# A change to a kernel

A Trainium2 kernel in raw Bass. Each change is traced through the code before it is run; then its result is given, and at the end why.

## The inputs

From the reference program:

~~~python
D_MODEL = 1024
BATCH = 1
SEQ = 1024
DEPTH = 1
DEC_BATCH = 8
DEC_SEQ = 8
PAST_LEN = 2048
PAGE_SIZE = 128
HEAD_DIM = 64
N_RWKV_HEADS = 8
RWKV_WIDTH = N_RWKV_HEADS * HEAD_DIM
N_Q_HEADS = 8
N_KV_HEADS = 2
GROUP = N_Q_HEADS // N_KV_HEADS
ATT_WIDTH = N_Q_HEADS * HEAD_DIM
KV_WIDTH = N_KV_HEADS * HEAD_DIM
MIX_WIDTH = RWKV_WIDTH + ATT_WIDTH
DECAY_LORA = 64
AAA_LORA = 64
GATE_LORA = 128
RWKV_COLS = 3 * RWKV_WIDTH + DECAY_LORA + AAA_LORA + GATE_LORA
IN_COLS = RWKV_COLS + ATT_WIDTH + 2 * KV_WIDTH
RWKV_SPLITS = (RWKV_WIDTH, 2 * RWKV_WIDTH, 3 * RWKV_WIDTH,
               3 * RWKV_WIDTH + DECAY_LORA, 3 * RWKV_WIDTH + DECAY_LORA + AAA_LORA)
WINDOW = 128
ROPE_THETA = 500000.0
ROPE_DIM = HEAD_DIM // 4
D_FF = 2816
N_ADA = 9
NORM_EPS = 1e-5
LNX_EPS = 64e-5
NEG_INF = -1e30
kernel_name = 'hymba_rwkv7_swa_sink_macaron_adaln_step'
~~~

The reference program's inputs, by name, type and shape:

~~~text
x_prompt: float32 [1, 1024, 1024]
x_sample: float32 [8, 8, 1024]
c_prompt: float32 [1, 1024]
c_sample: float32 [8, 1024]
state_wkv: float32 [1, 8, 8, 64, 64]
state_shift: float32 [1, 8, 1792]
cache_k: float32 [1, 8, 128, 2, 64]
cache_v: float32 [1, 8, 128, 2, 64]
w_ada: float32 [1, 1024, 9216]
b_ada: float32 [1, 9216]
norm_ffn1: float32 [1, 1024]
ffn1_w_gu: float32 [1, 1024, 5632]
ffn1_w_down: float32 [1, 2816, 1024]
norm_mix: float32 [1, 1024]
w_in: float32 [1, 1024, 2560]
mu_shift: float32 [1, 1792]
rwkv_w0: float32 [1, 512]
rwkv_w2: float32 [1, 64, 512]
rwkv_a0: float32 [1, 512]
rwkv_a2: float32 [1, 64, 512]
rwkv_g2: float32 [1, 128, 512]
rwkv_k_k: float32 [1, 512]
rwkv_k_a: float32 [1, 512]
rwkv_r_k: float32 [1, 8, 64]
ln_x_w: float32 [1, 512]
ln_x_b: float32 [1, 512]
attn_sinks: float32 [1, 8]
w_out: float32 [1, 1024, 1024]
norm_ffn2: float32 [1, 1024]
ffn2_w_gu: float32 [1, 1024, 5632]
ffn2_w_down: float32 [1, 2816, 1024]
norm_final: float32 [1024]
~~~

## The kernel

This version passes the check below. Parts that the changes do not touch are left out, as marked.

~~~python
from contextlib import ExitStack
import numpy as np
import concourse.bass as bass
from concourse import mybir
F32 = mybir.dt.float32
F32R = mybir.dt.float32r
ALU = mybir.AluOpType
ACT = mybir.ActivationFunctionType
AX = mybir.AxisListType
P = 128
D = 1024
KD = D // P
NP_TOK = 1024
NSEQ = 8
TSEQ = 8
NS_TOK = NSEQ * TSEQ
T = NP_TOK + NS_TOK
D_FF = 2816
# ... lines 19 to 27 left out
TILES = [(0, 368), (368, 368), (736, 352)]
TW = 368
NT = len(TILES)
# ... lines 31 to 50 left out
WT_AT = HL_AT + KD * TB
ACT_AT = WT_AT + 64 * KB
TMP_AT = ACT_AT + 4 * TB
END = 229368
SLOT = 1472
# ... lines 56 to 60 left out
def make_constants():
# ... lines 62 to 73 left out
    before, upto = lo[:, None] < lc[None, :], lo[:, None] <= lc[None, :]
# ... lines 75 to 119 left out
class Core:
    def __init__(self, nc, dram, ctx):
        self.nc, self.dram, self.ctx = nc, dram, ctx
        self.phase_sems = []
        self.psum = [ctx.enter_context(nc.psum_tensor(f"bank{i}", [P, 512], F32)) for i in range(8)]
# ... lines 125 to 148 left out
        self.last = self.at("last", KEPT_AT + 1536, [P, 9, UC])
# ... lines 150 to 163 left out
    def sem(self, name):
        sem = self.nc.alloc_semaphore(name)
        self.phase_sems.append(sem)
        return sem
# ... lines 168 to 177 left out
def per_seq(ap):
    return ap.rearrange("p (s t) -> p s t", t=TSEQ)
def over_tokens(ap):
    return ap.unsqueeze(2).broadcast_to([P, NSEQ, TSEQ])
class Ada:
    def __init__(self, k, name, buffers, bank):
        self.k, self.bank = k, k.psum[bank]
# ... lines 185 to 192 left out
    def product(self, pe, q, b, count):
        pe.wait_ge(self.loaded[b], 16 * count)
        for h in range(2):
            for j in range(4):
                ins = pe.matmul(self.bank[32 * j:32 * j + 32, 0:256], self.k.cT[:, 2 * q + h, :],
                                self.buffers[b][:, h, 256 * j:256 * j + 256], start=(q == 0 and h == 0),
                                stop=(q == 3 and h == 1))
        ins.then_inc(self.used, 1)
# ... lines 201 to 225 left out
class Norm:
    def __init__(self, k, name, i_shift, bank, sq_at, t_at, root_at):
        self.k, self.i_shift = k, i_shift
        self.bank = k.psum[bank:bank + NT]
# ... lines 230 to 240 left out
    def squares(self, act, t, j, after=None):
        a, n = TILES[t]
        if t >= 1:
            act.wait_ge(self.sq_used, 2 * t + j - 1)
        if after is not None:
            act.wait_ge(after, 2 * t + j + 1)
        act.activation(self.sq[j][:, :, 0:n], self.k.x[:, 4 * j:4 * j + 4, a:a + n], ACT.Square).then_inc(self.sq_done, 1)
# ... lines 248 to 290 left out
    def scaled(self, dve, t, inverse_next):
        for c in range(KD):
            self.step(dve, t, c)
            if c == 4 and inverse_next:
                self.inverse(dve, t + 1)
        if t == NT - 1:
            self.samples(dve)
    def low(self, dve, t, c, done):
        a, n = self.spans(t)
        dve.wait_ge(self.hi_done, KD * t + c + 1)
        dve.scalar_tensor_tensor(self.k.hl[:, c, a:a + n], self.t[c % 4][:, 0:n], self.k.mod(self.i_shift, c),
                                 self.k.hh[:, c, a:a + n].bitcast(F32), ALU.add, ALU.subtract).then_inc(done, 1)
# ... lines 303 to 364 left out
def three_passes(pe, out, pairs):
    last = len(pairs) - 1
    for n, (wh, wl, rh, rl) in enumerate(pairs):
        pe.matmul(out, wh, rh, start=(n == 0), stop=False)
        pe.matmul(out, wh, rl, start=False, stop=False)
        ins = pe.matmul(out, wl, rh, start=False, stop=(n == last))
    return ins
def add_gated(dve, k, i_gate, c, tile, bank, scratch):
    a, n = TILES[tile]
    np_ = min(n, NP_TOK - a)
    if isinstance(c, int):
        x, gate = k.x[:, c, :], k.mods[:, i_gate * KD + c, :]
    else:
        x = k.x[:, bass.ds(c, 1), :].rearrange("p o n -> p (o n)")
        gate = k.mods[:, bass.ds(c + i_gate * KD, 1), :].rearrange("p o s -> p (o s)")
    ins = dve.scalar_tensor_tensor(x[:, a:a + np_], bank[:, 0:np_], gate[:, 0:1], x[:, a:a + np_], ALU.mult, ALU.add)
    if np_ < n:
        ins = dve.tensor_tensor(per_seq(scratch), per_seq(bank[:, np_:n]), over_tokens(gate[:, 1:9]), ALU.mult)
# ... lines 383 to 385 left out
class Inputs:
# ... lines 387 to 397 left out
        self.x_turned, self.x_low, self.x_high = (k.sem(n) for n in ("x_turned", "x_low", "x_high"))
# ... lines 399 to 470 left out
    def act(self, act):
        k, norm = self.k, self.norm
        def evac(j):
            n = self.tokens(j)
            act.wait_ge(self.x_turned, j + 1)
            act.copy(k.x[:, 0:4, P * j:P * j + n], k.psum[2 * (j % 2)][:, 0:4 * n].rearrange("p (c t) -> p c t", t=n)
                     ).then_inc(self.x_low, 1)
        def squares(t):
            act.wait_ge(self.x_low, 3 * t + 3)
            norm.squares(act, t, 0)
            act.wait_ge(self.x_high, 3 * t + 3)
            norm.squares(act, t, 1)
# ... lines 483 to 496 left out
    def dve(self, dve):
        k, norm, ada = self.k, self.norm, self.ada
        def evac(j):
            n = self.tokens(j)
            dve.wait_ge(self.x_turned, j + 1)
            dve.tensor_copy(k.x[:, 4:8, P * j:P * j + n], k.psum[2 * (j % 2) + 1][:, 0:4 * n].rearrange("p (c t) -> p c t", t=n)
                            ).then_inc(self.x_high, 1)
# ... lines 504 to 523 left out
OUT_WHOLE = 5
OUT_ORDER = [(n, t) for n in range(OUT_WHOLE) for t in range(NT)] + [(n, t) for t in range(NT) for n in range(OUT_WHOLE, KD)]
class OutWeights:
    SPLITS = (43520, 51712, 28 * KB, 59904)
    def __init__(self, k):
        self.w = k.dram["w_out"][0]
        self.first = k.at("w_out_first", X_AT + 18 * TB, [P, KD, P])
# ... lines 531 to 534 left out
        self.hi_done, self.lo_done = k.sem("w_out_hi_done"), k.sem("w_out_lo_done")
# ... lines 536 to 543 left out
SH = 272
S_TILES = [(SH * t, SH) for t in range(4)]
KH = KD // 2
BLK_W = KH * P
BLK_X = KH * SH
# ... lines 549 to 557 stand in the diff
SNAP_AT = XHI_AT + 7 * 4 * BLK_X
TMP0_AT = SNAP_AT + 5 * 4 * SH
ROOT_AT = TMP0_AT + 4 * BLK_W
SLOT0_AT = WT_AT
SLOT1_HI_AT = SLOT0_AT + 2 * 7 * 4 * BLK_W
SCRATCH_AT = SLOT1_HI_AT + 7 * 4 * BLK_W
# ... lines 564 to 571 left out
def after(eng, sem, n):
    if not isinstance(n, int) or n > 0:
        eng.wait_ge(sem, n)
class BlockNorm:
    W = SH // 4
    def __init__(self, k, name, i_shift, t0, mean_at, spread_banks, sq, roots):
# ... lines 578 to 580 left out
        self.sq_done, self.sq_used, self.root_done, self.inv_done, self.spread_mm, self.xhat_done, self.h_done, self.smp_done = (
            k.sem(f"{name}_{n}") for n in ("sq_done", "sq_used", "root_done", "inv_done", "spread_mm", "xhat_done", "h_done",
                                           "smp_done"))
    def mean(self, t):
        bank, col = self.mean_at[t - self.t0]
        return bank[:, col:col + self.W]
    def squares(self, act, t, j):
        a, n = S_TILES[t]
        q = 2 * (t - self.t0) + j
        after(act, self.sq_used, q - len(self.sq) + 1)
        act.activation(self.sq[q % len(self.sq)][:].rearrange("p (c n) -> p c n", c=KH), self.k.x[:, KH * j:KH * j + KH, a:a + n],
                       ACT.Square).then_inc(self.sq_done, 1)
    def means(self, pe, t, j):
        q, w = 2 * (t - self.t0) + j, self.W
        bank, col = self.mean_at[t - self.t0]
# ... lines 596 to 608 left out
    def spread(self, pe, t, bank=None):
        w = self.W
        bank = bank or self.spread_banks[t - self.t0]
# ... lines 612 to 619 left out
    def shifted(self, act, t, c, out, n_before):
        n = min(SH, NP_TOK - S_TILES[t][0])
        act.wait_ge(self.xhat_done, n_before + 1)
        act.activation(out[:, 0:n], out[:, 0:n], ACT.Identity, scale=self.k.mod(self.i_shift + 1, c),
                       bias=self.k.mod(self.i_shift, c)).then_inc(self.h_done, 1)
    def samples(self, dve, j, block):
        mods, n = self.k.mods, NP_TOK - S_TILES[3][0]
        view = block.rearrange("p (c n) -> p c n", c=KH)[:, :, n:SH].rearrange("p c (s t) -> p c s t", t=TSEQ)
        def over(i):
            return mods[:, i * KD + KH * j:i * KD + KH * j + KH, 1:9].unsqueeze(3).broadcast_to([P, KH, NSEQ, TSEQ])
        dve.drain()
# ... lines 631 to 645 stand in the diff
    SETS = [3, 2, 3, 2, 0, 1, 2, 0, 1, 2]
    EARLY = 4
    LAST = 7
    def __init__(self, k):
        self.k = k
        self.weight = k.at("y_weight", B12_AT, [P, D])
        rows = [k.at(f"y_rows{j}", SLOT0_AT + 4096 * (j - self.EARLY), [P, KD, P]) for j in range(self.EARLY, len(self.TOKENS))]
        self.rows = [k.x[:, :, a:a + n] for a, n in self.TOKENS[:self.EARLY]] + [r[:] for r in rows]
        self.sums = k.at("y_sums", SUMS_AT, [P, len(self.TOKENS), 4])
        self.weight_in, self.x_final, self.turned, self.squared, self.root_done, self.inv_done, self.half_done, self.half_scaled, self.act_scaled, self.rows_done, self.y_out = (
            k.sem(f"y_{n}") for n in ("weight_in", "x_final", "turned", "squared", "root_done", "inv_done", "half_done", "half_scaled", "act_scaled", "rows_done", "y_out"))
    def bank(self, j, h):
        return self.k.psum[(0, 2, 6, 4)[self.SETS[j]] + h][0:self.TOKENS[j][1], :].rearrange("p (c n) -> p c n", n=P)
# ... lines 659 to 662 left out
    def weight_of(self, j, h):
        return self.weight[0:self.TOKENS[j][1], D // 2 * h:D // 2 * h + D // 2].rearrange("p (c n) -> p c n", n=P)
    def turn(self, pe, j, chunks):
        a, n = self.TOKENS[j]
# ... lines 667 to 674 stand in the diff
    def pe_tile(self, pe, j):
        if j >= self.EARLY:
            pe.wait_ge(self.x_final, 1)
        self.set_free(pe, j)
        self.turn(pe, j, range(KD)).then_inc(self.turned, 1)
# ... lines 680 to 691 left out
        return act.activation(self.row(j, h), self.bank(j, h), ACT.Square, accum_out=self.col(j, h))
# ... lines 693 to 697 left out
    def squares(self, act, j):
        act.wait_ge(self.turned, j + 1)
        self.square(act, j, 0)
        self.square(act, j, 1)
        self.root(act, j)
# ... lines 703 to 717 left out
    def half_scale(self, act, j, of):
        act.wait_ge(self.inv_done, j + 1)
        act.activation(self.row(j, 0), of, ACT.Copy, scale=self.col(j, 3)).then_inc(self.act_scaled, 1)
# ... lines 721 to 724 left out
    def scaled(self, dve, j):
        self.inverse(dve, j)
        if j == 0:
            dve.wait_ge(self.weight_in, 16)
        dve.scalar_tensor_tensor(self.row(j, 1), self.bank(j, 1), self.col(j, 3), self.weight_of(j, 1),
                                 ALU.mult, ALU.mult).then_inc(self.rows_done, 1)
# ... lines 731 to 733 left out
    def pool(self, pool):
        pool.wait_ge(self.weight_in, 16)
        for j in range(self.LAST):
            row = self.row(j, 0)
            pool.wait_ge(self.act_scaled, j + 1)
# ... lines 739 to 744 left out
    def sync(self, sp):
        k = self.k
        for j, (a, n) in enumerate(self.TOKENS):
            sp.wait_ge(self.rows_done, j + 1)
            if j < len(self.TOKENS) - 1:
                sp.wait_ge(self.half_scaled, j + 1)
            else:
                sp.wait_ge(self.act_scaled, self.LAST + 1)
# ... lines 753 to 759 left out
def ffn(k, name, w_gu, w_down, i_shift):
    nc = k.nc
    first = i_shift == 0
    i_gate = i_shift + 2
    FC = 2
    NGRP = D_FF // P // FC
    NU = FC * NT
    ND = KD * NT
# ... lines 768 to 777 left out
    scratch = k.at(f"{name}_scratch", TMP_AT + 4 * SLOT, [P, 2, NS_TOK])
# ... lines 779 to 783 left out
    act_done, dn_mm, dn_free = (k.sem(f"{name}_{n}") for n in ("act_done", "dn_mm", "dn_free"))
    gu = w_gu[0].rearrange("(k p) (h f n) -> p f k h n", p=P, h=2, n=P)
    dn = w_down[0].rearrange("(g c p) n -> p g c n", p=P, c=FC)
    if first:
# ... lines 788 to 795 left out
        gate, gate_turned, gate_n = ada, inputs.turned, 2
    else:
        gate, gate_turned, gate_n = Ada(k, "gate2", [WT_AT + 43520], 7), k.psum[7][:, 256:512], 0
        wo, out_scratch = k.w_out, k.at("w_out_scratch", WT_AT + 61440, [P, 2, NS_TOK])
        out_mm, out_free, x_whole = k.sem("w_out_mm"), k.sem("w_out_free"), k.sem("x_whole")
        NOUT = len(OUT_ORDER)
        outputs = Outputs(k)
    LATE = range(1, 4) if first else range(1, 1)
    with nc.Block() as block:
# ... lines 805 to 912 left out
        def _(pe):
# ... lines 914 to 921 left out
            def down(g, t, c, banks=4):
# ... lines 923 to 951 left out
            def group(g, modulation=False):
# ... lines 953 to 1106 left out
        def _(dve):
# ... lines 1108 to 1128 left out
            def summed(g, v, banks=4):
                t, c = v // KD, v % KD
                dve.wait_ge(dn_mm, ND * g + v + 1)
                add_gated(dve, k, i_gate, c, t, k.psum[4 + v % banks], scratch[:, v % 2]).then_inc(dn_free, 1)
            def group(g, modulation=False):
# ... lines 1134 to 1180 left out
            def last_group():
# ... lines 1182 to 1199 left out
                dve.wait_ge(dn_lo_done, NGRP)
                win.high(dve, 0)
                finish_mods(dve, k, 4)
                for v in range(ND):
# ... lines 1204 to 1215 left out
                    dve.wait_ge(dn_mm, ND * g + v + 1)
                    dve.scalar_tensor_tensor(k.x[:, c, a:NP_TOK], bank[:, 0:NP_TOK - a], gate_of[:, 0:1], k.x[:, c, a:NP_TOK],
                                             ALU.mult, ALU.add)
                    dve.tensor_tensor(per_seq(last_scratch[:, c]), per_seq(bank[:, NP_TOK - a:n]), over_tokens(gate_of[:, 1:9]),
                                      ALU.mult).then_inc(dn_free, 1)
# ... lines 1221 to 1230 left out
            dve.sem_inc(dn_free, 4)
# ... lines 1232 to 1234 left out
            if first:
# ... lines 1236 to 1240 left out
                dve.wait_ge(gate.used, 4 * gate_n + 2)
# ... lines 1242 to 1254 left out
def block_ffn(k, name, w_gu, w_down, i_shift):
    nc = k.nc
    i_gate = i_shift + 2
    FC = 2
    NGRP = D_FF // P // FC
    ND = 2 * KD
# ... lines 1261 to 1272 left out
    scratch = k.at(f"{name}_scratch", SCRATCH_AT, [P, 2, NS_TOK])
    x_raw = k.at(f"{name}_x_raw", XLO_AT, [P, 7 * BLK_X])
    x_lo = k.at(f"{name}_x_lo", XLO_AT, [P, 7 * BLK_X], F32R)
    x_hi = k.at(f"{name}_x_hi", XHI_AT, [P, 7 * BLK_X], F32R)
# ... lines 1277 to 1281 left out
    norms = [BlockNorm(k, f"{name}_n0", i_shift, 0, [(k.psum[4], 384), (k.psum[5], 384)], [k.psum[4], k.psum[5]], first_sq,
# ... lines 1283 to 1289 left out
    p1_taken, p5_used, p6_used, p7_used, p2_used, p4_used, c12_done = (
        k.sem(f"{name}_{n}") for n in ("p1_taken", "p5_used", "p6_used", "p7_used", "p2_used", "p4_used", "c12_done"))
    silu1_done, silu2_done, gated1, gated2, high1, high2, act1_done, act2_done, inv_taken = (
        k.sem(f"{name}_{n}") for n in ("silu1_done", "silu2_done", "gated1", "gated2", "high1", "high2", "act1_done", "act2_done",
# ... lines 1294 to 1300 stand in the diff
    wo = k.w_out
    out_mm, out_free, x_whole = k.sem("w_out_mm"), k.sem("w_out_free"), k.sem("x_whole")
    outputs = Outputs(k)
    def w_blk(i):
        return slice(BLK_W * i, BLK_W * i + BLK_W)
    def x_blk(i):
        return slice(BLK_X * i, BLK_X * i + BLK_X)
    def of_unit(g, j):
        return FC * g + j
    def b_blocks(q):
        if q == 0:
            return raw_h[0][:, 0:BLK_X], raw_h[1][:, 0:BLK_X], raw_h[0][:, BLK_X:], raw_h[1][:, BLK_X:]
        return x_raw[:, x_blk(X_B11)], b12[:], x_raw[:, x_blk(X_B21)], x_raw[:, x_blk(X_B22)]
    def chunk_of(q, t, c):
        b11, b12_, b21, b22 = b_blocks(q)
        block = (b11 if c < KH else b21) if t % 2 == 0 else (b12_ if c < KH else b22)
        return block[:, SH * (c % KH):SH * (c % KH) + SH]
# ... lines 1318 to 1331 stand in the diff
            def up_block(out, f, h, half, loaded):
                ks = slice(KH * half, KH * half + KH)
                src = gu[:, f, ks, h] if isinstance(f, int) else gu[:, bass.ds(f, 1), ks, h].rearrange("p o k n -> p (o k) n")
                sp.dma_start(out.rearrange("p (k n) -> p k n", n=P), src).then_inc(loaded, 16)
# ... lines 1336 to 1354 left out
            def next_group(G, g):
                next_up(G, 0, g)
                next_up(G, 1, g)
                sp.wait_ge(dn_mm, ND * G + ND)
                load_dn(g)
            first_up(0)
            gate.load(sp, 8, 0, 0)
            for n in range(2, KD):
                sp.wait_ge(wo.lo_done, n - 1)
                wo.load(sp, n, n % 2, wo.raw[n % 2])
                if 3 <= n <= 5:
                    sp.wait_ge(gate.used, n - 2)
                    gate.load(sp, 8, n - 2, 0)
            sp.wait_ge(k.wkv_out, 16 * (2 * PAIRS + 1))
            sp.wait_ge(out_mm, NT * OUT_WHOLE + 2 * 3 + 1)
            first_up(1)
            for i in (X_B11, X_B22, X_B21):
                wait_x_low(sp, 0, i)
            sp.wait_ge(sum_t4, 1)
            sp.wait_ge(sum_t3, 1)
            load_dn(0)
# ... lines 1376 to 1387 stand in the diff
            def out_low(n):
                pool.wait_ge(wo.hi_done, n + 1)
                pool.tensor_tensor(wo.lo[n % 4], wo.raw[n % 2][:], wo.hi[n % 4].bitcast(F32), ALU.subtract).then_inc(wo.lo_done, 1)
            def pieces(at):
                return [slice(a, a + BLK_W) for a in range(at.start, at.stop, BLK_W)]
            def sum_s3(G, j, tmp=None):
                a21 = up_tmp[j] if tmp is None else tmp
                pool.wait_ge(a1_in[j], 32 * G + 32)
                after(pool, prod_done[W_S3], of_unit(G, j) - 1)
                pool.tensor_tensor(up_raw[j][:, w_blk(W_S3)], up_raw[j][:, w_blk(W_A11)], a21[:], ALU.subtract).then_inc(s3_done, 1)
# ... lines 1398 to 1415 left out
            def group(G):
                up_lows(G, 1)
                sum_s3(G + 1, 0)
                dn_low(G)
                sum_s1(G + 1, 0)
                sum_s3(G + 1, 1)
                up_lows(G + 1, 0)
                sum_s1(G + 1, 1)
            def minus(out, x, y):
# ... lines 1425 to 1440 stand in the diff
                pool.wait_ge(norm.h_done, 2 * KH)
                pool.wait_ge(norm.smp_done, 1)
                pool.wait_ge(prod_done[X_T1], n)
                minus(x_raw[:, x_blk(X_T1)], b12_, b11).then_inc(sum_t1, 1)
                pool.wait_ge(norm.h_done, 3 * KH)
                pool.wait_ge(norm.smp_done, 2)
                pool.wait_ge(prod_done[X_T3], n)
                minus(x_raw[:, x_blk(X_T3)], b22, b12_).then_inc(sum_t3, 1)
                pool.drain()
                minus(x_raw[:, x_blk(X_T2)], b22, x_raw[:, x_blk(X_T1)]).then_inc(sum_t2, 1)
                up_low(NGRP, 0, 0)
                pool.drain()
                pool.wait_ge(norm.h_done, 4 * KH)
                pool.wait_ge(prod_done[X_T4], n)
                minus(x_raw[:, x_blk(X_T4)], b21, x_raw[:, x_blk(X_T2)]).then_inc(sum_t4, 1)
                up_low(NGRP, 0, 1)
            for n in range(1, KD):
                out_low(n)
            sum_s3(0, 0, first_tmp[0])
            sum_s1(0, 0, first_tmp[0])
# ... lines 1461 to 1467 stand in the diff
            up_lows(G, 1)
            sum_s3(G + 1, 0)
            dn_low(G)
# ... lines 1471 to 1480 left out
        def _(pe):
            def product(G, j, i, x_new=None):
# ... lines 1483 to 1502 left out
                for c in range(KH):
                    w, x = slice(BLK_W * i + P * c, BLK_W * i + P * c + P), slice(BLK_X * i + SH * c, BLK_X * i + SH * c + SH)
                    pe.matmul(out, up_hi[j][:, w], x_hi[:, x], start=(c == 0), stop=False)
# ... lines 1506 to 1526 stand in the diff
                for j in range(FC):
                    for i in range(7):
                        product(G, j, i, x_new if j == 0 else None)
                for v in range(ND):
                    down(G, v)
            def output_projection():
                norm = norms[0]
                for v, (n, t) in enumerate(OUT_ORDER):
                    a, w = TILES[t]
                    pe.wait_ge(wo.lo_done, n + 1)
                    if v >= 4:
                        pe.wait_ge(out_free, v - 3)
                    three_passes(pe, k.psum[v % 4][:, 0:w],
                                 [(wo.hi[n % 4][:, c], wo.lo[n % 4][:, c], k.hh[:, c, a:a + w], k.hl[:, c, a:a + w])
                                  for c in range(KD)]).then_inc(out_mm, 1)
                    if v in (4, 6, 8, 10):
                        gate.product(pe, v // 2 - 2, 0, v // 2 - 1)
                    if v == 14:
                        gate.turn(pe, 0, gate_turned)
                    if v in (18, 21):
                        norm.means(pe, v // 3 - 6, 0)
                        norm.means(pe, v // 3 - 6, 1)
                    if v in (19, 22):
                        norm.spread(pe, v // 3 - 6)
# ... lines 1551 to 1557 stand in the diff
            pe.wait_ge(out_free, len(OUT_ORDER))
            for j in range(FC):
                for i in range(7):
                    product(0, j, i, 0 if j == 0 else None)
            early_means()
            with pe.Fori(1, NGRP - 1) as g:
                group(g)
            G = NGRP - 1
            for j in range(FC):
                for i in range(7):
                    product(G, j, i)
                    if j == 0 and i == 5:
                        pe.wait_ge(norms[1].inv_done, 2)
                        norms[1].spread(pe, 2, k.psum[7])
                    if j == 1 and i == 0:
# ... lines 1573 to 1595 stand in the diff
                    outputs.pe_first_half(pe, v - KD + 2)
            outputs.pe_end(pe)
        @block.scalar
        def _(act):
            def take_p1(G, j):
                f = of_unit(G, j)
                act.wait_ge(prod_done[0], f + 1)
                after(act, p2_used, f - 1)
                act.copy(p1s[j][:], prod[0]).then_inc(p1_taken, 1)
            def swish2(G, j):
                act.wait_ge(c12_done, of_unit(G, j) + 1)
                act.activation(prod[3], prod[3], ACT.Silu).then_inc(silu2_done, 1)
            def swish1(G, j):
                act.wait_ge(p2_used, of_unit(G, j) + 1)
                act.wait_ge(act2_done, of_unit(G, j) + 1)
                act.activation(prod[3], p1s[j][:], ACT.Silu).then_inc(silu1_done, 1)
            def high(G, j, half, ready, done):
                act.wait_ge(ready, of_unit(G, j) + 1)
                act.copy(a_hi[:, j, SH * half:SH * half + SH], prod[3]).then_inc(done, 1)
            def second(G, j):
                swish2(G, j)
                high(G, j, 1, gated2, high2)
            def first(G, j):
                swish1(G, j)
                high(G, j, 0, gated1, high1)
            def up_high(G, j, part):
                for sem in ((s1_done, s4_done), (s3_done, s4_done))[part]:
                    act.wait_ge(sem, of_unit(G, j) + 1)
                act.copy(up_hi[j][:, PARTS[part]], up_raw[j][:, PARTS[part]]).then_inc(up_hi_done[part], 1)
            def dn_high(G):
                act.wait_ge(dn_in, 16 * G + 16)
                act.copy(dn_hi[:], dn_raw[:]).then_inc(dn_hi_done, 1)
            def group(G):
                take_p1(G, 0)
                second(G, 0)
# ... lines 1631 to 1639 stand in the diff
                up_high(G + 1, 1, 0)
                up_high(G + 1, 1, 1)
            def x_high(i, of):
                act.copy(x_hi[:, x_blk(i)], of).then_inc(x_hi_done, 1)
            def first_highs():
                b11, _, b21, b22 = b_blocks(0)
                act.wait_ge(out_mm, len(OUT_ORDER))
                act.drain()
                x_high(X_B11, b11)
# ... lines 1649 to 1663 stand in the diff
            def last_of_first_pass():
                G, norm = NGRP - 1, norms[1]
                def shifted(t, chunks, before):
                    for n, c in enumerate(chunks):
                        norm.shifted(act, t, c, chunk_of(1, t, c), before + n)
                take_p1(G, 0)
# ... lines 1670 to 1673 left out
                act.copy(p1s[0][:], k.psum[7][:, 0:SH]).then_inc(inv_taken, 1)
# ... lines 1675 to 1690 left out
                for i, sem in ((X_T3, sum_t3), (X_T2, sum_t2)):
# ... lines 1692 to 1701 left out
            for n in range(1, KD):
                act.wait_ge(wo.raw_in[n % 2], 48 * (n // 2 + 1))
                if n >= 4:
                    act.wait_ge(out_mm, NT * (n - 3))
                act.copy(wo.hi[n % 4], wo.raw[n % 2][:]).then_inc(wo.hi_done, 1)
            act.wait_ge(gate.used, 4)
            for part in range(2):
                up_high(0, 0, part)
            for t in range(2):
                act.wait_ge(x_whole, t + 1)
                act.wait_ge(wo.lo_done, KD)
# ... lines 1713 to 1720 left out
            second(0, 1)
            first(0, 1)
            norms[1].squares(act, 2, 0)
            for j in range(FC):
                for part in range(2):
                    up_high(1, j, part)
# ... lines 1727 to 1757 stand in the diff
            def sum_s2(G, j):
                raw = up_raw[j]
                dve.wait_ge(s3_done, of_unit(G, j) + 1)
                dve.wait_ge(a2_in[j], 32 * G + 32)
                dve.tensor_tensor(raw[:, w_blk(W_S2)], raw[:, w_blk(W_A22)], raw[:, w_blk(W_S3)], ALU.subtract)
            def sum_s4(j):
                raw = up_raw[j]
                dve.drain()
                dve.tensor_tensor(raw[:, w_blk(W_S4)], raw[:, w_blk(W_A12)], raw[:, w_blk(W_S2)], ALU.subtract).then_inc(s4_done, 1)
            def sum12(G, j):
# ... lines 1768 to 1777 left out
            def sum22(G, j):
                dve.wait_ge(prod_done[4], of_unit(G, j) + 1)
                dve.tensor_tensor(vs[:], vs[:], prod[4], ALU.add)
                dve.tensor_tensor(u2s[:], u2s[:], prod[4], ALU.add).then_inc(p7_used, 1)
            def sum11(G, j):
                n = of_unit(G, j) + 1
                dve.wait_ge(prod_done[5], n)
                dve.tensor_tensor(p1s[j][:], p1s[j][:], prod[5], ALU.add).then_inc(p2_used, 1)
            def low(G, j, half, ready, done):
                at = slice(SH * half, SH * half + SH)
                dve.wait_ge(ready, of_unit(G, j) + 1)
                dve.tensor_tensor(a_lo[:, j, at], prod[3], a_hi[:, j, at].bitcast(F32), ALU.subtract).then_inc(done, 1)
            def gated_second(G, j):
                dve.drain()
                dve.wait_ge(silu2_done, of_unit(G, j) + 1)
                dve.tensor_tensor(prod[3], prod[3], vs[:], ALU.mult).then_inc(gated2, 1)
            def gated_first(G, j):
                dve.wait_ge(prod_done[6], of_unit(G, j) + 1)
                dve.tensor_tensor(u2s[:], u2s[:], prod[6], ALU.add).then_inc(p4_used, 1)
                dve.drain()
                dve.wait_ge(silu1_done, of_unit(G, j) + 1)
                dve.tensor_tensor(prod[3], prod[3], u2s[:], ALU.mult).then_inc(gated1, 1)
            def unit(G, j):
                sum12(G, j)
                sum22(G, j)
                gated_second(G, j)
                sum11(G, j)
# ... lines 1805 to 1820 stand in the diff
                        sum_s4(1)
            def x_low(i, of, q=0):
                dve.wait_ge(x_hi_done, x_high_count(q, i))
                dve.tensor_tensor(x_lo[:, x_blk(i)], of, x_hi[:, x_blk(i)].bitcast(F32), ALU.subtract).then_inc(x_lo_done, 1)
            def output_projection():
                norm = norms[0]
                dve.wait_ge(k.x_back, 32)
                for v, (n, t) in enumerate(OUT_ORDER):
# ... lines 1829 to 1834 left out
                    dve.wait_ge(out_mm, v + 1)
                    add_gated(dve, k, 5, n, t, k.psum[v % 4], scratch[:, v % 2]).then_inc(out_free, 1)
                    if n == KD - 1 and t < 2:
                        dve.drain().then_inc(x_whole, 1)
                    if v == 14:
                        sum_s2(0, 0)
                        sum_s4(0)
                    if v == 12:
                        gate.copy(dve, 0)
                    if v == 15:
                        gate.add(dve, 0, i_gate, gate_turned)
# ... lines 1846 to 1852 stand in the diff
                dve.drain()
                dve.tensor_tensor(t2, b22, t1, ALU.subtract).then_inc(sum_t2, 1)
                x_low(X_T1, t1)
# ... lines 1856 to 1867 stand in the diff
                    for c in chunks:
                        norm.xhat(dve, t, c, chunk_of(1, t, c))
                norm.inverse(dve, 2)
                norm.inverse(dve, 3)
                unit(G, 0)
                sum_s2(G + 1, 0)
# ... lines 1874 to 1878 left out
                dve.wait_ge(prod_done[X_B11], n)
                xhats(2, range(0, KH))
                sum12(G, 1)
                dve.wait_ge(prod_done[X_B22], n)
                xhats(3, range(KH, KD))
                norm.samples(dve, 1, x_raw[:, x_blk(X_B22)])
                sum22(G, 1)
                gated_second(G, 1)
                sum11(G, 1)
                low(G, 1, 1, high2, act2_done)
# ... lines 1889 to 1895 stand in the diff
                        sum_s2(G + 1, 1)
                    if v == 10:
                        sum_s4(1)
                    if v == 13:
                        dve.wait_ge(sum_t1, 2)
                        x_low(X_B11, x_raw[:, x_blk(X_B11)], 1)
                for i, before in ((X_T1, (sum_t2,)), (X_T2, (sum_t4,)), (X_B22, (sum_t3,)), (X_T3, ()), (X_B21, ()), (X_T4, ())):
                    for sem in before:
                        dve.wait_ge(sem, 2)
# ... lines 1905 to 1934 stand in the diff
                outputs.scaled(dve, j)
class InWeights:
    def __init__(self, k):
# ... lines 1938 to 1941 left out
        self.first = [k.at(f"w_in_first{j}", WT_AT + 4 * KB * j, [P, KD, P]) for j in range(2)]
# ... lines 1943 to 1947 left out
        self.hi_done, self.lo_done, self.mm_done = (k.sem(f"w_in_{n}_done") for n in ("hi", "lo", "mm"))
# ... lines 1949 to 1953 left out
        f, sem = WIN_ORDER[n], self.loaded[n % 2]
# ... lines 1955 to 1959 left out
    def high(self, dve, n):
        dve.wait_ge(self.loaded[n % 2], 32 * (n // 2 + 1))
        dve.tensor_copy(self.split_of(n)[0][:], self.raw_of(n)[:]).then_inc(self.hi_done, 1)
    def low(self, pool, n):
        hi, lo = self.split_of(n)
        pool.wait_ge(self.hi_done, n + 1)
        pool.tensor_tensor(lo[:], self.raw_of(n)[:], hi[:].bitcast(F32), ALU.subtract).then_inc(self.lo_done, 1)
# ... lines 1967 to 1983 left out
        ins = pe.matmul(bank[32 * t:32 * t + 8, 0:n], k.c("to_rows")[:, 8 * m:8 * m + 8], sq[:, a:a + n],
                        start=(m == 0), stop=(m == PAIRS - 1))
# ... lines 1986 to 1991 left out
        ins = row_to_heads(k, pe, banks[t], m, t, rows)
    return ins
def rwkv_keys(k, win, u_last, max_done, ss_done, t_done, o_done, kk_ready, last_done):
# ... lines 1995 to 2004 left out
    sum_done, exp_done, b_done, bonus_in, bonus_mm, bonus_done, scaled = (
        k.sem(f"pr_{n}") for n in ("sum_done", "exp_done", "b_done", "bonus_in", "bonus_mm", "bonus_done", "scaled"))
# ... lines 2007 to 2036 left out
    def tensor_part(pe, turn_last):
# ... lines 2038 to 2057 left out
        def back(q):
# ... lines 2059 to 2212 left out
def input_projection(k):
# ... lines 2214 to 2224 left out
    hi_done, lo_done, mm_done = win.hi_done, win.lo_done, win.mm_done
# ... lines 2226 to 2235 left out
    zeroed, tab_in, roped, sink_in, v_mm, v_done, rows_done, v_out = (
# ... lines 2237 to 2252 left out
    def bank(n, t):
        return k.psum[3 + t] if n == 1 else k.psum[t]
# ... lines 2255 to 2271 left out
    with k.nc.Block() as block:
# ... lines 2273 to 2348 left out
        def _(pe):
            def product(n, t):
# ... lines 2351 to 2598 left out
        def _(dve):
# ... lines 2600 to 2603 left out
            def add_previous(n, t):
# ... lines 2605 to 2615 left out
                if t == 2:
                    second = TILES[1][0]
# ... lines 2618 to 2711 left out
        self.bank = [k.psum[2 * s + n] for n in range(2)]
# ... lines 2713 to 2748 left out
def rwkv_heads(k):
# ... lines 2750 to 2804 left out
    def unit(i):
        t, m = FINISH[i]
        a, n = FTILES[t]
        return m, a, n, slice(32 * t, 32 * t + 8)
# ... lines 2809 to 2821 left out
    with k.nc.Block() as block:
        @block.gpsimd
        def _(pool):
# ... lines 2825 to 2866 left out
            def low(i):
                pool.wait_ge(f_hi, i + 1)
                pool.tensor_tensor(tokens(k.hl, i), tokens(k.u, i), tokens(k.hh, i).bitcast(F32), ALU.subtract).then_inc(f_lo, 1)
# ... lines 2870 to 2887 left out
        def _(pe):
# ... lines 2889 to 3039 left out
            def back(i):
# ... lines 3041 to 3050 left out
            def gate(i):
# ... lines 3052 to 3185 left out
        def _(dve):
# ... lines 3187 to 3235 left out
            def scaled(i):
                dve.wait_ge(f_back, i + 1)
                m, a, n, _ = unit(i)
                o = tokens(k.u, i)
                dve.scalar_tensor_tensor(o, o, k.p2("ln_x_w", m), work_bank(i)[:, 0:n], ALU.mult, ALU.mult).then_inc(f_scaled, 1)
# ... lines 3241 to 3329 left out
        def _(act):
# ... lines 3331 to 3351 left out
            def high(i):
                act.wait_ge(f_out, i + 1)
                act.copy(tokens(k.hh, i), tokens(k.u, i)).then_inc(f_hi, 1)
# ... lines 3355 to 3481 left out
~~~

## The check

Each version is built for the chip and then run in the instruction-level simulator with its race detector on. The run must end, and the outputs must be finite and agree with the reference within bounds. A version can fail by a data race, a semaphore race, a deadlock, NaN or inf, wrong values, a read of memory that it has not written, or a refusal by the build. The simulator fills memory that was never written with NaN and refuses most reads of bytes that still belong to an earlier tile.

## Change 1, to the kernel above

~~~diff
--- before.py
+++ after.py
@@ -549,9 +549,8 @@
 PRODUCTS = ("p1", "p5", "p6", "p3", "p7", "p2", "p4")
 W_A11, W_S1, W_S2, W_S4, W_S3, W_A12, W_A22 = range(7)
 X_B11, X_T1, X_T2, X_B22, X_T3, X_B21, X_T4 = range(7)
-HIGH_ORDER = ((X_B11, X_T1, X_B22, X_T2, X_B21, X_T4, X_T3), (X_B11, X_T1, X_B22, X_T3, X_T2, X_B21, X_T4))
-LOW_ORDER = ((X_B11, X_T1, X_T2, X_T4, X_T3), (X_B11, X_T1, X_T2, X_B22, X_T3, X_B21, X_T4))
-LOW_POOL = (X_B22, X_B21)
+HIGH_ORDER = ((X_B11, X_T1, X_B22, X_T2, X_B21, X_T3, X_T4), (X_B11, X_T1, X_B22, X_T3, X_T2, X_B21, X_T4))
+LOW_ORDER = ((X_B11, X_T1, X_T2, X_B22, X_T3, X_B21, X_T4), (X_B11, X_T1, X_T2, X_B22, X_T3, X_B21, X_T4))
 PARTS = (slice(0, 4 * BLK_W), slice(4 * BLK_W, 7 * BLK_W))
 XLO_AT = HH_AT
 XHI_AT = XLO_AT + 7 * 4 * BLK_X
@@ -631,15 +630,16 @@
         dve.tensor_tensor(view, view, over(self.i_shift + 1), ALU.mult)
         dve.drain()
         dve.tensor_tensor(view, view, over(self.i_shift), ALU.add).then_inc(self.smp_done, 1)
-def add_gated_to(dve, k, i_gate, c, tile, bank, scratch):
+def add_gated_to(dve, k, i_gate, c, tile, bank):
     a, n = tile
     np_ = min(n, NP_TOK - a)
     x, gate = k.x[:, c, :], k.mods[:, i_gate * KD + c, :]
+    if np_ < n:
+        dve.tensor_tensor(per_seq(bank[:, np_:n]), per_seq(bank[:, np_:n]), over_tokens(gate[:, 1:9]), ALU.mult)
     ins = dve.scalar_tensor_tensor(x[:, a:a + np_], bank[:, 0:np_], gate[:, 0:1], x[:, a:a + np_], ALU.mult, ALU.add)
     if np_ < n:
-        ins = dve.tensor_tensor(per_seq(scratch), per_seq(bank[:, np_:n]), over_tokens(gate[:, 1:9]), ALU.mult)
         dve.drain()
-        dve.tensor_tensor(x[:, NP_TOK:T], x[:, NP_TOK:T], scratch, ALU.add)
+        ins = dve.tensor_tensor(x[:, NP_TOK:T], x[:, NP_TOK:T], bank[:, np_:n], ALU.add)
     return ins
 class Outputs:
     TOKENS = [(0, 128), (128, 128), (256, 128), (384, 128), (816, 96), (912, 96), (1008, 80), (512, 104), (616, 104), (720, 96)]
@@ -667,8 +667,8 @@
         for c in chunks:
             ins = pe.transpose(self.bank(j, c // 4)[:, c % 4], self.k.x[:, c, a:a + n], self.k.c("ident"))
         return ins
-    def set_free(self, pe, j):
-        before = [i for i in range(j) if self.SETS[i] == self.SETS[j]]
+    def set_free(self, pe, j, every=False):
+        before = [i for i in range(j) if every or self.SETS[i] == self.SETS[j]]
         if before:
             pe.wait_ge(self.rows_done, before[-1] + 1)
             pe.wait_ge(self.act_scaled, before[-1] + 1)
@@ -1294,7 +1294,7 @@
                                        "inv_taken"))
     dn_mm, dn_free = k.sem(f"{name}_dn_mm"), k.sem(f"{name}_dn_free")
     sum_t1, sum_t2, sum_t3, sum_t4 = (k.sem(f"{name}_sum_t{n}") for n in range(1, 5))
-    x_hi_done, x_lo_done, x_lo_pool = (k.sem(f"{name}_x_{n}") for n in ("hi_done", "lo_done", "lo_pool"))
+    x_hi_done, x_lo_done = (k.sem(f"{name}_x_{n}") for n in ("hi_done", "lo_done"))
     gu = w_gu[0].rearrange("(k p) (h f n) -> p f k h n", p=P, h=2, n=P)
     dn = w_down[0].rearrange("(g c p) n -> p g c n", p=P, c=FC)
     gate, gate_turned = Ada(k, "gate2", [SLOT0_AT + 28 * BLK_W], 7), k.psum[7][:, 256:512]
@@ -1318,14 +1318,11 @@
     def x_high_count(q, i):
         return 7 * q + HIGH_ORDER[q].index(i) + 1
     def wait_x_low(eng, q, i):
-        if q == 0 and i in LOW_POOL:
-            eng.wait_ge(x_lo_pool, LOW_POOL.index(i) + 1)
-        else:
-            eng.wait_ge(x_lo_done, len(LOW_ORDER[0]) * q + LOW_ORDER[q].index(i) + 1)
+        eng.wait_ge(x_lo_done, 7 * q + LOW_ORDER[q].index(i) + 1)
     def down_tile(q, v):
         return S_TILES[2 * q + 1 - v // KD]
-    def down_bank(v, last):
-        return k.psum[4 + (v % 2 if last and v >= KD else v % 3)]
+    def down_bank(v, banks):
+        return k.psum[4 + (v + 1) % 2] if banks == 2 else k.psum[4 + v % banks]
     with nc.Block() as block:
         @block.sync
         def _(sp):
@@ -1376,12 +1373,12 @@
             with sp.Fori(0, NGRP - 1) as g:
                 next_group(g, g + 1)
             next_group(NGRP - 1, 0)
-            with sp.Fori(0, NGRP - 1) as g:
-                next_group(g + NGRP, g + 1)
             for sem in (sum_t1, sum_t3):
                 sp.wait_ge(sem, 2)
             sp.dma_start(outputs.weight[:], k.dram["norm_final"].rearrange("(o n) -> o n", o=1).broadcast_to([P, D])
                          ).then_inc(outputs.weight_in, 16)
+            with sp.Fori(0, NGRP - 1) as g:
+                next_group(g + NGRP, g + 1)
             outputs.sync(sp)
         @block.gpsimd
         def _(pool):
@@ -1425,16 +1422,6 @@
                 for a in range(0, BLK_X, 2 * SH):
                     ins = pool.tensor_tensor(out[:, a:a + 2 * SH], x[:, a:a + 2 * SH], y[:, a:a + 2 * SH], ALU.subtract)
                 return ins
-            def x_low(i, of):
-                pool.wait_ge(x_hi_done, x_high_count(0, i))
-                minus(x_lo[:, x_blk(i)], of, x_hi[:, x_blk(i)].bitcast(F32)).then_inc(x_lo_pool, 1)
-            def first_sums():
-                b11, b12_, b21, b22 = b_blocks(0)
-                pool.wait_ge(norms[0].h_done, 2 * KD)
-                pool.wait_ge(out_mm, len(OUT_ORDER))
-                minus(x_raw[:, x_blk(X_T3)], b22, b12_).then_inc(sum_t3, 1)
-                x_low(X_B22, b22)
-                x_low(X_B21, b21)
             def second_sums():
                 b11, b12_, b21, b22 = b_blocks(1)
                 n, norm = FC * NGRP, norms[1]
@@ -1461,7 +1448,6 @@
             up_lows(0, 0)
             sum_s3(0, 1, first_tmp[1])
             sum_s1(0, 1, first_tmp[1])
-            first_sums()
             with pool.Fori(0, NGRP - 1) as g:
                 group(g)
             G = NGRP - 1
@@ -1506,21 +1492,19 @@
                     pe.matmul(out, up_hi[j][:, w], x_lo[:, x], start=False, stop=False)
                     ins = pe.matmul(out, up_lo[j][:, w], x_hi[:, x], start=False, stop=(c == KH - 1))
                 ins.then_inc(prod_done[i], 1)
-            def down(G, v, last=False):
+            def down(G, v, banks=4):
                 a = SH * (1 - v // KD)
                 if v == 0:
                     pe.wait_ge(dn_lo_done, G + 1)
                     pe.wait_ge(act2_done, FC * G + FC)
                 elif v == KD:
                     pe.wait_ge(act1_done, FC * G + FC)
-                if last and v >= KD:
-                    pe.wait_ge(dn_free, ND * G + v - 1)
-                elif v >= 3:
-                    pe.wait_ge(dn_free, ND * G + v - 2)
+                if v >= banks:
+                    pe.wait_ge(dn_free, ND * G + v - banks + 1)
                 else:
                     after(pe, dn_free, ND * G)
                 c = v % KD
-                three_passes(pe, down_bank(v, last)[:, 0:SH],
+                three_passes(pe, down_bank(v, banks)[:, 0:SH],
                              [(dn_hi[:, f, P * c:P * c + P], dn_lo[:, f, P * c:P * c + P], a_hi[:, f, a:a + SH], a_lo[:, f, a:a + SH])
                               for f in range(FC)]).then_inc(dn_mm, 1)
             def group(G, x_new=None):
@@ -1551,7 +1535,7 @@
             def early_means():
                 norm = norms[1]
                 for v in range(ND):
-                    down(0, v)
+                    down(0, v, 3)
                     if v in (4, 7, 10, 13):
                         norm.means(pe, 2 + (v // 3 - 1) // 2, (v // 3 - 1) % 2)
             output_projection()
@@ -1573,23 +1557,27 @@
                         pe.wait_ge(inv_taken, 1)
                         norms[1].spread(pe, 3, k.psum[7])
             for v in range(ND):
-                down(G, v)
+                down(G, v, 3)
             pe.wait_ge(norms[1].xhat_done, 2 * KD)
             group(NGRP, 1)
-            with pe.Fori(NGRP + 1, 2 * NGRP - 1) as g:
+            with pe.Fori(NGRP + 1, 2 * NGRP - 3) as g:
                 group(g)
+            for G in (2 * NGRP - 3, 2 * NGRP - 2):
+                pe.wait_ge(dn_free, ND * G)
+                for j in range(FC):
+                    for i in range(7):
+                        product(G, j, i)
+                        if i == 1:
+                            outputs.pe_tile(pe, FC * (G - 2 * NGRP + 3) + j)
+                outputs.set_free(pe, FC * (G - 2 * NGRP + 3) + 2, True)
+                for v in range(ND):
+                    down(G, v)
             G = 2 * NGRP - 1
-            pe.wait_ge(dn_free, ND * G)
             for j in range(FC):
                 for i in range(7):
                     product(G, j, i)
-                    if i in (1, 5):
-                        outputs.pe_tile(pe, 2 * j + i // 5)
-            outputs.set_free(pe, 4)
-            pe.wait_ge(outputs.rows_done, outputs.EARLY)
-            pe.wait_ge(outputs.act_scaled, outputs.EARLY)
             for v in range(ND):
-                down(G, v, True)
+                down(G, v, 3 if v < KD + 3 else 2)
                 if v in (KD + 1, KD + 3, KD + 5):
                     outputs.pe_tile(pe, 4 + (v - KD - 1) // 2)
                 if v >= KD + 5:
@@ -1631,9 +1619,8 @@
                 dn_high(G)
                 first(G, 0)
                 take_p1(G, 1)
-                swish2(G, 1)
+                second(G, 1)
                 up_high(G + 1, 0, 0)
-                high(G, 1, 1, gated2, high2)
                 swish1(G, 1)
                 up_high(G + 1, 0, 1)
                 high(G, 1, 0, gated1, high1)
@@ -1649,15 +1636,15 @@
                 act.wait_ge(sum_t1, 1)
                 x_high(X_T1, x_raw[:, x_blk(X_T1)])
                 x_high(X_B22, b22)
+                up_high(0, 1, 0)
                 act.wait_ge(sum_t2, 1)
                 x_high(X_T2, x_raw[:, x_blk(X_T2)])
-                up_high(0, 1, 0)
-                take_p1(0, 0)
                 x_high(X_B21, b21)
+                act.wait_ge(sum_t3, 1)
+                x_high(X_T3, x_raw[:, x_blk(X_T3)])
                 act.wait_ge(sum_t4, 1)
                 x_high(X_T4, x_raw[:, x_blk(X_T4)])
-                act.wait_ge(sum_t3, 1)
-                x_high(X_T3, x_raw[:, x_blk(X_T3)])
+                take_p1(0, 0)
                 up_high(0, 1, 1)
                 second(0, 0)
                 first(0, 0)
@@ -1727,31 +1714,41 @@
                 if j == 0:
                     norms[1].squares(act, 2, 1)
                     norms[1].squares(act, 3, 0)
-            norms[1].squares(act, 3, 1)
+                    norms[1].squares(act, 3, 1)
             act.wait_ge(norms[1].sq_used, 4)
             norms[1].roots(act, 2)
             norms[1].roots(act, 3)
             with act.Fori(1, NGRP - 1) as g:
                 group(g)
             last_of_first_pass()
-            with act.Fori(NGRP, 2 * NGRP - 1) as g:
+            with act.Fori(NGRP, 2 * NGRP - 3) as g:
                 group(g)
+            for G in (2 * NGRP - 3, 2 * NGRP - 2):
+                n = FC * (G - 2 * NGRP + 3)
+                take_p1(G, 0)
+                second(G, 0)
+                dn_high(G)
+                first(G, 0)
+                outputs.squares(act, n)
+                take_p1(G, 1)
+                outputs.half_scale(act, n, outputs.bank(n, 0))
+                second(G, 1)
+                up_high(G + 1, 0, 0)
+                swish1(G, 1)
+                up_high(G + 1, 0, 1)
+                high(G, 1, 0, gated1, high1)
+                outputs.squares(act, n + 1)
+                outputs.half_scale(act, n + 1, outputs.bank(n + 1, 0))
+                up_high(G + 1, 1, 0)
+                up_high(G + 1, 1, 1)
             G = 2 * NGRP - 1
             take_p1(G, 0)
-            outputs.squares(act, 0)
             second(G, 0)
+            dn_high(G)
             first(G, 0)
-            dn_high(G)
-            outputs.half_scale(act, 0, outputs.bank(0, 0))
-            outputs.squares(act, 1)
             take_p1(G, 1)
-            outputs.half_scale(act, 1, outputs.bank(1, 0))
-            outputs.squares(act, 2)
             second(G, 1)
             first(G, 1)
-            outputs.half_scale(act, 2, outputs.bank(2, 0))
-            outputs.squares(act, 3)
-            outputs.half_scale(act, 3, outputs.bank(3, 0))
             outputs.act_end(act)
         @block.vector
         def _(dve):
@@ -1805,16 +1802,16 @@
                 low(G, j, 1, high2, act2_done)
                 gated_first(G, j)
                 low(G, j, 0, high1, act1_done)
-            def summed(G, q, v, last=False):
+            def summed(G, q, v, banks=4):
                 dve.wait_ge(dn_mm, ND * G + v + 1)
-                return add_gated_to(dve, k, i_gate, v % KD, down_tile(q, v), down_bank(v, last), scratch[:, v % 2]).then_inc(dn_free, 1)
-            def group(G, q):
+                return add_gated_to(dve, k, i_gate, v % KD, down_tile(q, v), down_bank(v, banks)).then_inc(dn_free, 1)
+            def group(G, q, banks=4):
                 unit(G, 0)
                 sum_s2(G + 1, 0)
                 sum_s4(0)
                 unit(G, 1)
                 for v in range(ND):
-                    summed(G, q, v)
+                    summed(G, q, v, banks)
                     if v == 8:
                         sum_s2(G + 1, 1)
                     if v == 10:
@@ -1846,7 +1843,9 @@
                         finish_mods(dve, k, i_gate)
             def first_sums():
                 b11, b12_, b21, b22 = b_blocks(0)
-                t1, t2, t4 = (x_raw[:, x_blk(i)] for i in (X_T1, X_T2, X_T4))
+                t1, t2, t3, t4 = (x_raw[:, x_blk(i)] for i in (X_T1, X_T2, X_T3, X_T4))
+                sum_s2(0, 1)
+                sum_s4(1)
                 dve.wait_ge(norms[0].h_done, 2 * KD)
                 dve.tensor_tensor(t1, b12_, b11, ALU.subtract).then_inc(sum_t1, 1)
                 x_low(X_B11, b11)
@@ -1856,12 +1855,11 @@
                 dve.drain()
                 dve.tensor_tensor(t4, b21, t2, ALU.subtract).then_inc(sum_t4, 1)
                 x_low(X_T2, t2)
-                sum_s2(0, 1)
-                sum_s4(1)
+                x_low(X_B22, b22)
+                dve.tensor_tensor(t3, b22, b12_, ALU.subtract).then_inc(sum_t3, 1)
+                x_low(X_T3, t3)
+                x_low(X_B21, b21)
                 x_low(X_T4, t4)
-                dve.wait_ge(sum_t3, 1)
-                x_low(X_T3, x_raw[:, x_blk(X_T3)])
-                dve.wait_ge(x_lo_pool, len(LOW_POOL))
             def last_of_first_pass():
                 G, n, norm = NGRP - 1, FC * NGRP, norms[1]
                 def xhats(t, chunks):
@@ -1889,7 +1887,7 @@
                 gated_first(G, 1)
                 low(G, 1, 0, high1, act1_done)
                 for v in range(ND):
-                    summed(G, 0, v)
+                    summed(G, 0, v, 3)
                     if v < KH:
                         xhats(2, (KH + v,))
                     if v == 8:
@@ -1905,30 +1903,40 @@
                     x_low(i, x_raw[:, x_blk(i)], 1)
             output_projection()
             first_sums()
-            with dve.Fori(0, NGRP - 1) as g:
+            group(0, 0, 3)
+            with dve.Fori(1, NGRP - 1) as g:
                 group(g, 0)
             last_of_first_pass()
-            with dve.Fori(NGRP, 2 * NGRP - 1) as g:
+            with dve.Fori(NGRP, 2 * NGRP - 3) as g:
                 group(g, 1)
+            for G in (2 * NGRP - 3, 2 * NGRP - 2):
+                for j in range(FC):
+                    sum12(G, j)
+                    sum22(G, j)
+                    gated_second(G, j)
+                    sum11(G, j)
+                    low(G, j, 1, high2, act2_done)
+                    gated_first(G, j)
+                    low(G, j, 0, high1, act1_done)
+                    outputs.scaled(dve, FC * (G - 2 * NGRP + 3) + j)
+                    if j == 0:
+                        sum_s2(G + 1, 0)
+                        sum_s4(0)
+                for v in range(ND):
+                    summed(G, 1, v)
+                    if v == 8:
+                        sum_s2(G + 1, 1)
+                    if v == 10:
+                        sum_s4(1)
             G = 2 * NGRP - 1
             for j in range(FC):
-                if j:
-                    outputs.scaled(dve, 1)
-                sum12(G, j)
-                sum22(G, j)
-                gated_second(G, j)
-                sum11(G, j)
-                low(G, j, 1, high2, act2_done)
-                outputs.scaled(dve, 2 * j)
-                gated_first(G, j)
-                low(G, j, 0, high1, act1_done)
-            outputs.scaled(dve, 3)
+                unit(G, j)
             for v in range(ND):
-                summed(G, 1, v, True)
+                summed(G, 1, v, 3 if v < KD + 3 else 2)
                 if v >= KD - 1:
                     dve.drain().then_inc(outputs.x_final, 1)
-                if v in (KD + 3, KD + 5, KD + 7):
-                    outputs.scaled(dve, 4 + (v - KD - 3) // 2)
+                if v in (KD + 4, KD + 6, KD + 7):
+                    outputs.scaled(dve, {4: 4, 6: 5, 7: 6}[v - KD])
             for j in range(outputs.LAST, len(outputs.TOKENS)):
                 outputs.weighted(dve, j)
             for j in range(outputs.LAST, len(outputs.TOKENS)):
~~~

### Trace

1. The diff in order.
   - First-pass orders become high B11,T1,B22,T2,B21,T3,T4 and low B11,T1,T2,B22,T3,B21,T4. `LOW_POOL` and `x_lo_pool` go.
   - `add_gated_to` scales the sample columns inside the PSUM bank, without `scratch`.
   - `set_free` gains `every`.
   - `wait_x_low` counts by 7, and `down_bank` takes 4, 3 or 2 banks.
   - The weight DMA moves before the second sp loop.
   - Pool loses `first_sums`.
   - PE down uses four banks, or three in groups 0, NGRP-1 and the first 11 products of the last group, and two in its last 5 products.
   - Output tiles 0 to 3 move into groups 2·NGRP-3 and 2·NGRP-2.
   - ACT and DVE orders follow, and `squares(3,1)` moves earlier.

2. `add_gated_to`: each instruction has one PSUM input (`bank`) beside SBUF `gate` or `x`, and the output is fp32. That keeps the Trainium skill's PSUM rules of one tensor input from PSUM and 4-byte writes for VectorE. The multiply writes bank columns 208:272, `dve.drain()` follows, then the add reads them. `then_inc(dn_free, 1)` now sits on that add, the last reader of the bank, so no release comes early.

3. First-pass counts. DVE runs x_low B11, T1, T2, B22, T3, B21, T4, which is `LOW_ORDER[0]`. Its waits on `x_hi_done` are 1, 2, 4, 3, 6, 5, 7. ACT prints B11, T1, B22, T2, B21, T3, T4, which is `HIGH_ORDER[0]`. The second pass starts from 7, and DVE's printed order there is unchanged. The sp waits become 1, 4 and 6.

4. Can first_sums stall? ACT puts `up_high(0, 1, 0)` before T2, which needs s1_done 2 and s4_done 2. DVE gives s4 first, at `sum_s4(1)`, before t1. Its `sum_s2(0, 1)` needs s3_done 2 from pool and a2_in[1]. Pool reaches that after `up_lows(0, 0)`, fed by ACT's earlier `up_high(0, 0, part)`. `first_up(1)` waits for out_mm 22 of 24, and nothing there waits on DVE's sums. No cycle forms.

5. Waits lost with pool's `first_sums`, ahead of its t3: h_done 2·KD and out_mm 24. DVE waits for both itself before t3 (`out_mm, v + 1` for all 24 products, then h_done). Could t3 overwrite `first_tmp[1]`? t3 follows x_low(T2), which needs x_hi_done 4; ACT reaches that only after `up_high(0, 1, 0)` waited for s1_done 2. Pool's sum_s1(0, 1) has therefore finished. Pool's next write, `up_lows(0, 1)`, depends on ACT's `up_high(0, 1, ·)`, issued after `act.wait_ge(out_mm, len(OUT_ORDER))`. Those waits are carried.

6. t3 in place: `sum_t3` 1 releases x_high(T3), and x_low(T3) waits for count 6. `sum_t3` rises once on DVE and once, a pass later, on pool; ACT and sp waited for 1 long before. `load_dn(0)` follows sum_t4, sum_t3 and the B11, B22 and B21 lows, so the first-pass raw blocks have been read.

7. Four banks in the loops: product v writes bank 4+v%4 and waits dn_free ND·G+v-3, so v-4 is free. For v<4 it waits ND·G, the whole previous group. DVE passes the same count: `group(0, 0, 3)` against `down(0, v, 3)`, `summed(G, 0, v, 3)` against `down(G, v, 3)`.

8. Bank 7 holds norm data as well. Suppose group 0's means lie there (the lines for `mean_at` are left out). Does PE's v=3 of group 1 overwrite them before ACT's `roots`? Down waits act2_done 4, which follows high2 of group 1 on ACT, after roots in its strict FIFO. At NGRP-1, `spread(pe, 2, k.psum[7])` waits inv_done 2; DVE's inverses come after group NGRP-2's sums, bank 7 of v=15 included. Before group NGRP, PE waits `xhat_done, 2 * KD`. All three crossings are ordered.

9. `squares(act, 3, 1)` before up_high(1,1): it may need sq_used up to 3, which PE's means give by v=10. Down 10 needs dn_free 8, that is, sums 0 to 7. DVE's `sum_s4(1)` comes after sum 10 and does not need this square. It cannot block.

10. Weight DMA: it waits for sum_t1 and sum_t3 at 2, the last printed uses of b12. Second sums need products of groups up to NGRP-1 and loads of groups up to NGRP, whose load is issued by `next_group(NGRP - 1, 0)` just before. sp therefore does not block its own producers.

11. Group G=2·NGRP-3: PE waits dn_free ND·G, then tile 0 goes into banks 4,5 after j=0,i=1 and tile 1 into 6,7 after j=1,i=1. Columns 0:256 belong to first-pass tiles, since second-pass `down_tile` gives tiles 3 and 2 (544:1088). Square waits `turned`, so rows overwrite x after the transposes. `set_free(pe, 2, True)` waits rows_done 2 and act_scaled 2 before down. Square also reads bank h=1, but DVE's scaled follows `inverse`, after the root; half_scale uses bank h=0.

12. Cycle? ACT: first(G,0), squares(n), take_p1(G,1), half_scale(n). DVE: low(G,0), scaled(n), s2/s4, unit 1, scaled(n+1), sums. take_p1 needs product 0 of j=1, which does not need half_scale. Half_scale(n+1) precedes `up_high(G + 1, 1, 0)`, whose s4 needs down 10, which needs act_scaled n+2. The order is consistent. Group 2·NGRP-2 repeats it with tiles 2 and 3, and waits for 4 and 4.

13. Last group: v=8,9,10 use banks 6,4,5. v=11 uses 4+12%2=4 and waits dn_free +10, so v=9 is free; v=12 uses 5 and waits +11, so v=10 is free. Tile 6 (banks 6,7) follows down 13, which waited for +12, covering v=8. DVE uses the same formula.

14. Tail: scaled(4), (5), (6) come after sums 12, 14, 15. At v=13 PE's `pe_first_half` for tile 7 would need rows_done 5, at 14 tile 8 needs 6, at 15 tile 9 needs 7. Each down is issued before its wait, so DVE can reach each one. The body of `pe_first_half` is left out, but tiles 4, 5, 6 are turned after 9, 11, 13, ahead of those uses.

15. `SUMS_AT` is written two groups earlier than before, and its address line is left out. Nothing printed shows a conflict.

16. Weighing: no fault follows from the printed lines. The riskiest new access is down into bank 7 around the norm's spread, closed by `inv_done, 2` and `xhat_done, 2 * KD`; next is the bank 4/5 handover at v=11, closed by `v - banks + 1`. The remaining risk is the unseen placement of `y_sums`. The forecast is that the version passes.

Verdict before the run: it passes the check (chance of passing: 78 in 100).

### Result

The version passed the check. It also gave the right result on a Trainium2 chip.

## Why change 1 passed

A near version failed with a data race:

~~~text
PsumBankConflict: PSUM bank conflict (core 0): PE WRITE(bank4) and the earlier DVE READ(bank4) both use PSUM bank 4, partitions 0-31, and nothing orders them: the earlier instruction is DVE instruction #2864 and engine PE is only synchronized with DVE instructions through #2862.
[cut]
~~~

From that version to this one:

~~~diff
--- before.py
+++ after.py
@@ -1323,5 +1323,5 @@
         return S_TILES[2 * q + 1 - v // KD]
     def down_bank(v, banks):
-        return k.psum[4 + v % banks]
+        return k.psum[4 + (v + 1) % 2] if banks == 2 else k.psum[4 + v % banks]
     with nc.Block() as block:
         @block.sync
@@ -1493,5 +1493,5 @@
                     ins = pe.matmul(out, up_lo[j][:, w], x_hi[:, x], start=False, stop=(c == KH - 1))
                 ins.then_inc(prod_done[i], 1)
-            def down(G, v, banks=4, back=None):
+            def down(G, v, banks=4):
                 a = SH * (1 - v // KD)
                 if v == 0:
@@ -1500,7 +1500,6 @@
                 elif v == KD:
                     pe.wait_ge(act1_done, FC * G + FC)
-                back = banks if back is None else back
-                if v >= back:
-                    pe.wait_ge(dn_free, ND * G + v - back + 1)
+                if v >= banks:
+                    pe.wait_ge(dn_free, ND * G + v - banks + 1)
                 else:
                     after(pe, dn_free, ND * G)
@@ -1579,8 +1578,5 @@
                     product(G, j, i)
             for v in range(ND):
-                if v < KD:
-                    down(G, v, 3)
-                else:
-                    down(G, v, 2, 3 if v < KD + 2 else 2)
+                down(G, v, 3 if v < KD + 3 else 2)
                 if v in (KD + 1, KD + 3, KD + 5):
                     outputs.pe_tile(pe, 4 + (v - KD - 1) // 2)
@@ -1937,5 +1933,5 @@
                 unit(G, j)
             for v in range(ND):
-                summed(G, 1, v, 3 if v < KD else 2)
+                summed(G, 1, v, 3 if v < KD + 3 else 2)
                 if v >= KD - 1:
                     dve.drain().then_inc(outputs.x_final, 1)
~~~

The riskiest point is the last group's move from three banks to two. `down` waits dn_free ND·G+v-banks+1, so it promises only that product v-banks has been summed. That is enough when product v-banks is the bank's last user.

Here v=8, 9 and 10 stay on three banks: 6, 4, 5. They wait for +6, +7 and +8, so sums 5, 6 and 7 are done. At v=11, `(v + 1) % 2` gives bank 4 and +10 covers v=9; v=12 takes bank 5 and +11 covers v=10. DVE picks banks by the same expression, and its `then_inc(dn_free, 1)` sits on the bank's last reader: the add for v<8, and for v=8 to 15, which have no sample columns, the `scalar_tensor_tensor`.

The near version switched at v=8 to `4 + v % banks` with two banks, yet passed `3 if v < KD + 2 else 2` as `back`. Product 8 then wrote bank 4 after +6, while bank 4's last user, v=6, is released only at +7. Product 9 on bank 5 had +7 but needed +8. The message's bank 4 write against DVE #2864, with PE synchronized through #2862, is likely product 8 against sum 6.

The message states the conflict rule; the Trainium skill's PSUM page likewise forbids two engines in one bank and quadrant at once. The near version on a chip: not run.

The trace in hindsight. Step 13 decided it: it walked the change of banks, found v=9 and v=10 freed by +10 and +11, and covered v=8 before tile 6 takes banks 6,7. The waits of v=8, 9 and 10 it did not work out, though the near version broke at v=8 and 9; by `v - banks + 1` with three banks they come to +6, +7 and +8 and hold.

Step 5's `first_tmp[1]` overlap and step 8's means in bank 7 were suppositions about left-out lines. Step 14 assumed the body of `pe_first_half`, and step 15 left the place of `y_sums` open. The simulator pass shows no race, deadlock or unwritten read there in that run; the chip run adds a right result.

To carry over. When a rotation over PSUM banks changes its count part-way, find the last user of each bank around the switch and check that the wait's count includes that user's release, with producer and consumer choosing banks alike.
